# A change to a kernel

A Trainium2 kernel in raw Bass. Each change is traced through the code before it is run; then its result is given, and at the end why.

## The inputs

From the reference program:

~~~python
D_MODEL = 1024
BATCH = 1
SEQ = 512
DEPTH = 2
GRID_W = 64
CTX_LEN = 256
HEAD_DIM = 64
A_HEADS = D_MODEL // 128
A_KV_HEADS = A_HEADS // 4
A_GROUP = A_HEADS // A_KV_HEADS
B_HEADS = D_MODEL // 256
B_VDIM = 2 * HEAD_DIM
A_WIDTH = A_HEADS * HEAD_DIM
B_WIDTH = B_HEADS * B_VDIM
D_MIX = A_WIDTH + B_WIDTH
A_Q = A_HEADS * HEAD_DIM
A_KV = A_KV_HEADS * HEAD_DIM
B_QK = B_HEADS * 2 * HEAD_DIM
B_V = B_HEADS * B_VDIM
COL_SIZES = (A_Q, A_KV, A_KV, B_QK, B_QK, B_V)
D_IN = sum(COL_SIZES)
D_FF = ((8 * D_MODEL // 3 + 127) // 128) * 128
CONV_W = 3
Q_BLOCK = 128
ROPE_THETA = 10000.0
EPS = 1e-6
kernel_name = "hybrid_gqa_diffattn_convffn_dit"
_drawn_inputs = setup_inputs
def setup_inputs(seed: int = 0) -> dict:
    key = jax.random.key(seed)
    ks = jax.random.split(key, 24)
    f32 = jnp.float32
    nrm = lambda k, shape, s: jax.random.normal(k, shape, f32) * s
    return {
        "x": nrm(ks[0], (BATCH, SEQ, D_MODEL), 1.0),
        "c": nrm(ks[1], (BATCH, D_MODEL), 1.0),
        "ctx": nrm(ks[2], (BATCH, CTX_LEN, D_MODEL), 1.0),
        "c_ctx": nrm(ks[3], (D_MODEL,), 1.0),
        "w_ada": nrm(ks[4], (DEPTH, D_MODEL, 6 * D_MODEL), 0.3 * D_MODEL ** -0.5),
        "b_ada": nrm(ks[5], (DEPTH, 6 * D_MODEL), 0.02),
        "g_attn": 1.0 + nrm(ks[6], (DEPTH, D_MODEL), 0.02),
        "w_in": nrm(ks[7], (DEPTH, D_MODEL, D_IN), D_MODEL ** -0.5),
        "g_qa": 1.0 + nrm(ks[8], (DEPTH, HEAD_DIM), 0.02),
        "g_ka": 1.0 + nrm(ks[9], (DEPTH, HEAD_DIM), 0.02),
        "lam_q1": nrm(ks[10], (DEPTH, HEAD_DIM), 0.1),
        "lam_k1": nrm(ks[11], (DEPTH, HEAD_DIM), 0.1),
        "lam_q2": nrm(ks[12], (DEPTH, HEAD_DIM), 0.1),
        "lam_k2": nrm(ks[13], (DEPTH, HEAD_DIM), 0.1),
        "g_sub": 1.0 + nrm(ks[14], (DEPTH, B_VDIM), 0.02),
        "w_o": nrm(ks[15], (DEPTH, D_MIX, D_MODEL), D_MIX ** -0.5),
        "g_ffn": 1.0 + nrm(ks[16], (DEPTH, D_MODEL), 0.02),
        "w_up": nrm(ks[17], (DEPTH, D_MODEL, 2 * D_FF), D_MODEL ** -0.5),
        "conv_w": nrm(ks[18], (DEPTH, CONV_W, 2 * D_FF), CONV_W ** -0.5),
        "conv_b": nrm(ks[19], (DEPTH, 2 * D_FF), 0.02),
        "w_down": nrm(ks[20], (DEPTH, D_FF, D_MODEL), D_FF ** -0.5),
        "g_final": 1.0 + nrm(ks[21], (D_MODEL,), 0.02),
    }
def setup_inputs(seed=0):
    import zlib
    import numpy as np
    out = dict(_drawn_inputs(seed))
    spreads = {}
    factors = {'g_attn': 8.0,
     'g_qa': 8.0,
     'g_ka': 8.0,
     'lam_q1': 8.0,
     'lam_k1': 8.0,
     'lam_q2': 4.483,
     'lam_k2': 3.747,
     'g_sub': 8.0,
     'g_ffn': 8.0,
     'conv_b': 8.0,
     'g_final': 2.742}
    for name, (base, spread) in spreads.items():
        noise = np.random.default_rng([zlib.crc32(name.encode()), seed]).standard_normal(out[name].shape)
        drawn = base * np.exp(spread * noise) if base else spread * noise
        out[name] = __import__('jax').numpy.asarray(drawn.astype(out[name].dtype))
    for name, factor in factors.items():
        out[name] = (out[name] * factor).astype(out[name].dtype)
    return out
~~~

## The kernel

This version passes the check below. Parts that the changes do not touch are left out, as marked.

~~~python
import math
from contextlib import ExitStack
import concourse.bass as bass
from concourse import mybir
D = 1024
DEPTH = 2
SEQ, CTX = 512, 256
TOK = SEQ + CTX
GRID_W = 64
P = 128
HD = 64
KT = D // P
A_HEADS, A_KV, B_HEADS = D // 128, D // 512, D // 256
FF_TILES = ((8 * D // 3 + 127) // 128)
EPS = 1e-6
SCALE = HD ** -0.5
# ... lines 17 to 19 left out
UNIT_K = 2
IN_UNITS = KT // UNIT_K
PARTS = [8, 8, FF_TILES - 16]
LAYER_UNITS = 6 * IN_UNITS + KT + 2 * FF_TILES + len(PARTS) * KT
N_UNITS = DEPTH * LAYER_UNITS
RAW, RING = 2, 4
PROBS = 8
# ... lines 27 to 33 stand in the diff
LAM_INIT = [0.8 - 0.6 * math.exp(-0.3 * l) for l in range(DEPTH)]
S_IDENT, S_ONES = 0, 128
S_COS, S_SIN = 256, 512
S_BADA = 768
S_GATTN = S_BADA + DEPTH * N_ADA
S_GFFN = S_GATTN + DEPTH * KT
S_GFIN = S_GFFN + DEPTH * KT
# ... lines 41 to 50 left out
def in_unit(l, p, c):
    return unit0(l) + (2 * p + c) * IN_UNITS
def wo_unit(l):
    return unit0(l) + 6 * IN_UNITS
def up_unit(l, part):
    return wo_unit(l) + KT + sum(2 * n + KT for n in PARTS[:part])
# ... lines 57 to 60 left out
def unit_runs(a, b):
    cuts = [a] + [c for l in range(DEPTH) for c in (unit0(l), wo_unit(l)) if a < c < b] + [b]
# ... lines 63 to 66 left out
def chunk_plan():
    plan = []
    for l in range(DEPTH):
        last = l == DEPTH - 1
        for p in range(3):
            for c in range(2):
                ch = dict(l=l, p=p, c=c, q=len(plan), unit=in_unit(l, p, c), tiles=[])
# ... lines 74 to 90 left out
                    ch["tiles"].append(dict(t=t, maps=maps, v=v, cols=cols))
# ... lines 92 to 96 left out
        for x in ch["tiles"]:
# ... lines 98 to 117 left out
def attention_plan():
# ... lines 119 to 121 left out
    for l in range(DEPTH):
        for p in range(3):
            items = []
# ... lines 125 to 154 left out
            for i, it in enumerate(items):
                T = it["T"]
# ... lines 157 to 176 left out
def backbone(nc, x_in, cc_in, small_in, lam_in, ada_in, w_in, out, x_spill):
# ... lines 178 to 180 left out
    AX = mybir.AxisListType
    chunks = chunk_plan()
    phases = attention_plan()
    def chunk_of(l, p, c):
        return chunks[6 * l + 2 * p + c]
    def phase_of(l, p):
        return phases[3 * l + p]
    base = -(-nc.sbuf_base // 64) * 64
    KB = 1024
    R_X = base
    R_H = R_X + 35 * KB
    R_QKV = R_H + 48 * KB
    R_O = R_QKV + 48 * KB
    R_W = R_O + 24 * KB
    R_TAB = R_W + 40 * KB
    R_SMALL = R_TAB + 4 * KB
    at = [R_SMALL]
    def place(name, shape, dt, offset):
        return nc.alloc_sbuf_tensor_at(name, shape, dt, offset=offset)
# ... lines 200 to 206 left out
    x_sb = place("x_sb", [P, KT, TOK], f32, R_X)
    p_sb = place("p_sb", [P, PROBS, TOK], f32, R_X)
    ptmp = place("ptmp", [P, TOK], f32, R_X + 24 * KB)
    pt_at = [R_X + 27 * KB, R_X + 31 * KB, R_TAB]
    pt_hi = [place(f"pt_hi{i}", [P, SEQ], f32r, pt_at[i]) for i in range(TURNS)]
    pt_lo = [place(f"pt_lo{i}", [P, SEQ], f32r, pt_at[i] + 2 * KB) for i in range(TURNS)]
    raw = place("raw", [P, 6, CHUNK], f32, R_X)
    raw_10 = place("raw_10", [P, 6, CHUNK], f32, R_O + 12 * KB)
    raw_20 = place("raw_20", [P, 4, CHUNK], f32, R_O + 18 * KB)
    raw_20c = place("raw_20c", [P, 2, CHUNK], f32, R_TAB)
    rawsq = place("rawsq", [P, 6, CHUNK], f32, R_X + 9 * KB)
    split = place("split", [P, 2, 10, 2, HD], f32, R_X + 18 * KB)
    rope1 = place("rope1", [P, 6, HD], f32, R_X + 28 * KB)
    rope2 = place("rope2", [P, 6, HD], f32, R_X + 28 * KB + 1536)
    roped = place("roped", [P, 2, 6, HD], f32, R_X + 31 * KB)
    c_bc = place("c_bc", [P, 2, D], f32, R_X + 24 * KB)
    sqsum = place("sqsum", [P, TOK], f32, R_X + 32 * KB)
    h_hi = place("h_hi", [P, KT, TOK], f32r, R_H)
    h_lo = place("h_lo", [P, KT, TOK], f32r, R_H + 24 * KB)
    y_sb = place("y_sb", [P, KT, SEQ], f32, R_H)
    osq = place("osq", [P, 2, TOK], f32, R_H)
    dgo = place("dgo", [P, 4, P], f32, R_H + 6 * KB)
    qk = place("qk", [P, 12, TOK], f32r, R_QKV)
    v_hi = place("v_hi", [P, 6, 256], f32r, R_QKV + 36 * KB)
    v_lo = place("v_lo", [P, 6, 256], f32r, R_QKV + 42 * KB)
    oh = place("oh", [P, KT, TOK], f32r, R_QKV)
    ol = place("ol", [P, KT, TOK], f32r, R_QKV + 24 * KB)
    a_hi = place("a_hi", [P, 8, TOK], f32r, R_QKV)
    a_lo = place("a_lo", [P, 8, TOK], f32r, R_QKV + 24 * KB)
    o_sb = place("o_sb", [P, KT, TOK], f32, R_O)
    conv_g = place("conv_g", [P, TOK], f32, R_O)
    conv_v = place("conv_v", [P, TOK], f32, R_O + 3 * KB)
    sqt = place("sqt", [P, 2, TOK], f32, R_O)
    ht = place("ht", [P, 2, TOK], f32, R_O + 6 * KB)
# ... lines 241 to 246 stand in the diff
    w_hi = place("w_hi", [P, RING, UNIT], f32r, R_W + 8 * KB)
    w_lo = place("w_lo", [P, RING, UNIT], f32r, R_W + 24 * KB)
    tabs = place("tabs", [P, 4, 4, HD], f32, R_TAB)
    sm = small("sm", [P, S_END])
    mod = small("mod", [P, 2, DEPTH * N_ADA])
    ada_sum = small("ada_sum", [P, 2, 4])
# ... lines 253 to 260 left out
    head_ss = small("head_ss", [P, 36])
    head_sd = small("head_sd", [P, 36])
    head_r = small("head_r", [P, 36])
    nb = small("nb", [P, 8])
    rs = small("rs", [P, 8])
    ri = small("ri", [P, 8])
    rl = small("rl", [P, 8])
# ... lines 268 to 273 stand in the diff
        if (ch["p"], ch["c"]) == (2, 0):
            return raw_20[:, t, :] if t < 4 else raw_20c[:, t - 4, :]
        return raw[:, t, :]
    ident = sm[:, S_IDENT:S_IDENT + P]
    ones = sm[:, S_ONES:S_ONES + P]
    ctx = ExitStack()
    with ctx:
        ps = ctx.enter_context(nc.psum_tensor("ps", [P, 8, 512], f32))
# ... lines 282 to 285 left out
        c_loaded = sem("c_loaded")
        c_ready = sem("c_ready")
        ada_loaded = [sem("ada_loaded0"), sem("ada_loaded1")]
        first_ada_loaded = [sem(f"first_ada_loaded{i}") for i in range(FIRST_ADA // ADA_GROUP)]
        ada_used = sem("ada_used")
# ... lines 291 to 301 left out
        split_lo_done = sem("split_lo_done")
# ... lines 303 to 315 left out
        pv_done = sem("pv_done")
# ... lines 317 to 343 left out
        class Steps:
            def __init__(self, eng, s):
                self.eng, self.s, self.n, self.i, self.per, self.k = eng, s, 0, 0, 0, 0
            def mark(self, ins):
                self.k += 1
                ins.then_inc(self.s, 1)
# ... lines 350 to 362 left out
        def wait_unit(e, c, i=0):
            l, r = divmod(c, LAYER_UNITS)
            done_in = l * 6 + min(r, 6 * IN_UNITS) // IN_UNITS
            if r < 6 * IN_UNITS and r % IN_UNITS == IN_UNITS - 1:
                e.wait_ge(acc_done, chunks[l * 6 + r // IN_UNITS]["tiles"][-1]["acc"] + 1)
# ... lines 368 to 375 left out
        def norm_counts(j):
            tiles = sum(n_tiles(g) for g in norms[:j])
            hs = sum(len(g) * KT for g in norms[:j])
            return tiles, hs
# ... lines 380 to 392 left out
        @block.sync
        def _(sp):
            def load_unit(c, i=0, first=False):
                if not first:
                    sp.wait_ge(w_lo_done, 4 * i + (c - RAW + 1))
                n = unit_width(c)
                sp.dma_start(w_raw[:, c % RAW, 0:n], w_in[4 * i + c, :, 0:n]).then_inc(w_loaded[c % RAW], 16)
# ... lines 400 to 408 stand in the diff
                    with sp.Fori(0, (d - c) // RING) as i:
                        for j in range(RING):
                            load_unit(c + j, i)
            load_c()
            sp.dma_start(sm[:, :], small_in).then_inc(small_loaded, 16)
            sp.dma_start(lamv[:, :, :, :].rearrange("p l a k -> p (l a k)"), lam_in).then_inc(small_loaded, 16)
            for g in range(FIRST_ADA // ADA_GROUP):
                a = slice(g * ADA_GROUP, (g + 1) * ADA_GROUP)
                sp.dma_start(ada_first[:, a, :], ada_in[a, :, :].rearrange("a p k -> p a k")) \
                    .then_inc(first_ada_loaded[g], 16)
            sp.dma_start(x_sb[:, :, :], x_in).then_inc(x_loaded, 16)
            for n in range(RING):
                load_unit(n, first=n < RAW)
            a = FIRST_ADA
            for j in range(2):
                load_ada(a + j, first=True)
            for j in range(RING):
                load_unit(RING + j)
# ... lines 427 to 433 stand in the diff
                b = slice(g * ADA_GROUP, (g + 1) * ADA_GROUP)
# ... lines 435 to 452 stand in the diff
                with sp.Fori(0, n // 2) as i:
                    for j in (0, 2):
                        for unit in (u + j, u + j + 1):
                            load_unit(unit, i)
                        for tile in (a + j, a + j + 1):
                            load_ada(tile, i)
                a += 2 * n
                u = down_unit(0, part) + RING
                if part == 1:
                    units(u, u + KT)
                else:
                    for j in range(KT):
                        load_unit(u + j)
                        if part == 0 or j % 2 == 0:
                            load_ada(a)
                            a += 1
            assert a == DEPTH * N_ADA
            units(down_unit(0, len(PARTS) - 1) + KT + RING, N_UNITS)
        @block.gpsimd
        def _(pool):
# ... lines 473 to 477 left out
            def units(a, b):
                for c, d in unit_runs(a, b):
                    with pool.Fori(0, (d - c) // RING) as i:
                        for j in range(RING):
                            split_unit(c + j, i)
# ... lines 483 to 485 left out
            for l in range(DEPTH):
                for at_step, (what, p, *c) in enumerate(LAYER_STEPS):
                    if what == "project":
                        if LAYER_STEPS[at_step + 1][0] == "attend":
                            upto = in_unit(l, p, c[0]) + IN_UNITS + RING
                            units(done, upto)
                            done = upto
                        continue
                    for kind, s in phase_of(l, p)["order"]:
# ... lines 495 to 500 left out
                        nc.gpsimd.tensor_tensor(buf, buf, ri[:, sid % 8:sid % 8 + 1].broadcast_to([P, k]),
                                                ALU.mult).then_inc(scaled_done, 1)
# ... lines 503 to 523 left out
        def _(pe):
# ... lines 525 to 544 left out
            def turn_tile(x, last_item=None):
                if "tile" not in x:
                    return
                pe.wait_ge(split_lo_done, x["his"])
                for g, b, m, store in x["groups"]:
                    if g >= 2:
                        pe.wait_ge(qk_stored, g - 1)
                    if last_item is not None:
                        pe.wait_ge(pt_lo_done, last_item["T"][-1]["tid"] + 1)
# ... lines 554 to 560 left out
            def project(l, p, c):
# ... lines 562 to 564 left out
                for u in range(IN_UNITS):
# ... lines 566 to 570 left out
                    for x in ch["tiles"]:
                        t = x["t"]
                        if u == 0:
                            if last_item is not None:
                                if t == 0:
                                    pe.wait_ge(exp_done, last_item["S"][-1]["sid"] + 1)
                                elif t == 4:
                                    pe.wait_ge(pt_lo_done, last_item["T"][-1]["tid"] + 1)
                            elif prev:
                                pe.wait_ge(acc_copied, [y["acc"] for y in prev["tiles"] if y["t"] <= t][-1] + 1)
# ... lines 581 to 592 left out
                        for x in prev["tiles"][2 * u - 2:2 * u]:
                            turn_tile(x, last_item if x["t"] == 0 else None)
                if (p, c) == (2, 1):
                    for x in ch["tiles"]:
                        turn_tile(x)
            def attend(l, p):
                ph = phase_of(l, p)
                a, b = chunk_of(l, p, 0), chunk_of(l, p, 1)
                stored_all = [x["groups"][-1][0] + 1 for ch in (a, b) for x in ch["tiles"] if "tile" in x][-1]
# ... lines 602 to 605 left out
                pe.wait_ge(acc_copied, left["tiles"][-1]["acc"] + 1)
                for kind, s in ph["order"]:
                    it = s["item"]
                    if kind == "S":
# ... lines 610 to 618 left out
                        while k0 < it["k1"]:
                            k1 = min(k0 + 512, it["k1"])
                            at0 = k0 - it["k0"]
                            dst = ps[:, 2 * (sid % 2) + at0 // 512, 0:k1 - k0]
# ... lines 623 to 626 left out
                    elif kind == "T":
                        tid, j = s["tid"], s["j"]
                        if j == 0:
                            wait_probs(pe, it)
                        if tid >= TURNS:
                            pe.wait_ge(pt_lo_done, tid - TURNS + 1)
# ... lines 633 to 636 left out
                    else:
                        tid, j = s["tid"], s["j"]
# ... lines 639 to 641 left out
                        pe.wait_ge(pt_lo_done, tid + 1)
# ... lines 643 to 646 left out
                        mm.then_inc(pv_done, 1)
# ... lines 648 to 683 left out
            for l in range(DEPTH):
# ... lines 685 to 690 left out
                first = wo_unit(l)
# ... lines 692 to 711 left out
        def _(act):
            A = nc.scalar.activation
            step = Steps(act, act_step)
            def unit_hi(c, i=0):
# ... lines 716 to 720 left out
                A(w_hi[:, c % RING, 0:n], w_raw[:, c % RAW, 0:n], ACT.Copy).then_inc(w_hi_done, 1)
            def stats_sd(s, cols, width, n):
# ... lines 723 to 728 left out
                A(n_sd[:, 0:cols], ps[:, 5, 0:cols], ACT.Sqrt, bias=eps[:, :], scale=1.0 / width).then_inc(sd_done, 1)
# ... lines 730 to 743 left out
            def square_x(d, j, groups, i=0):
                T = groups[-1][1]
# ... lines 746 to 748 left out
                A(sqt[:, d % 2, 0:T], x_sb[:, 4 * i + d, 0:T], ACT.Square).then_inc(sq_done, 1)
            def tile_hi(ch, x):
                if x["v"]:
                    s0, n = x["v"]
                    act.wait_ge(acc_copied, x["acc"] + 1)
                    if n == 2:
                        src = raw_of(ch, x["t"])[:, s0 * HD:(s0 + 2) * HD].rearrange("p (k d) -> p k d", k=2) \
                            .unsqueeze(2).broadcast_to([P, 2, 2, HD])
                        dst = v_hi[:, x["t"], :].rearrange("p (k a d) -> p k a d", k=2, a=2)
                    else:
                        src = raw_of(ch, x["t"])[:, s0 * HD:(s0 + n) * HD]
                        dst = v_hi[:, x["t"], :]
                    A(dst, src, ACT.Copy).then_inc(v_hi_done, 1)
# ... lines 762 to 768 left out
                for s0, n, kind, _ in x["maps"]:
                    u = roped[:, i, s0:s0 + n, :]
                    if kind == "q":
                        ins = A(split[:, i, b:b + n, 0, :].bitcast(f32r), u, ACT.Copy, scale=SCALE)
                        b += n
                    else:
                        dst = split[:, i, b:b + 2 * n:2, :, :].bitcast(f32r)
                        ins = A(dst, u.unsqueeze(2).broadcast_to([P, n, 2, HD]), ACT.Copy)
                        b += 2 * n
                    ins.then_inc(split_hi_done, 1)
            def tile_store(x):
                for g, b, m, store in x.get("groups", []):
                    act.wait_ge(qk_turned, g + 1)
                    A(qk[:, store:store + m, x["t"] * P:(x["t"] + 1) * P],
                      ps[:, 6 + g % 2, 0:m * P].rearrange("p (m t) -> p m t", m=m), ACT.Copy).then_inc(qk_stored, 1)
            tiles = [x for ch in chunks for x in ch["tiles"] if "tile" in x]
            for n, x in enumerate(tiles):
                if n >= 2:
                    x["prev2"] = tiles[n - 2]["groups"][-1][0] + 1
            def chunk_copies(ch):
                q, l, p, c = ch["q"], ch["l"], ch["p"], ch["c"]
                for x in ch["tiles"]:
                    act.wait_ge(acc_done, x["acc"] + 1)
                    if (p, c) == (0, 1):
                        y = ch["prev"]["tiles"][x["t"]]
                        if "tile" in y:
# ... lines 795 to 800 stand in the diff
                    full = [x for x in ch["tiles"] if x["cols"][1] == CHUNK]
                    act.wait_ge(acc_copied, ch["tiles"][-1]["acc"] + 1)
                    n = len(full)
                    ins = A(rawsq[:, 0:n, :], raw[:, 0:n, :], ACT.Square)
                    if n < len(ch["tiles"]):
                        ins = A(rawsq[:, n:, 0:256], raw[:, n:6, 0:256], ACT.Square)
                    ins.then_inc(raw_squared, 1)
            def head_sd_step(ch):
                if ch["p"] == 0:
                    k = 2 * ch["l"] + ch["c"]
                    act.wait_ge(head_ss_done, k + 1)
                    n = 36 if len(ch["tiles"]) == 6 else 24
                    A(head_sd[:, 0:n], head_ss[:, 0:n], ACT.Sqrt, bias=eps[:, :], scale=1.0 / HD) \
                        .then_inc(head_sd_done, 1)
            def project(l, p, c):
                ch = chunk_of(l, p, c)
# ... lines 817 to 822 stand in the diff
                    if u == IN_UNITS - 1:
                        for x in xs:
                            tile_hi(prev, x)
                            tile_store(x)
                        chunk_copies(ch)
                        unit_hi(n + RING)
                    else:
# ... lines 830 to 834 left out
                if (p, c) == (2, 1):
                    for x in ch["tiles"]:
                        tile_hi(ch, x)
                        tile_store(x)
            def attend(l, p):
                waiting = []
                def exponentials(s):
# ... lines 842 to 844 left out
                    if m == 0:
                        dst = p_sb[:, it["slots"][s["qi"]], 0:k]
                        before = it["freed_by"][s["qi"]]
                        if before:
                            act.wait_ge(turned, before["T"][-1]["tid"] + 1)
                    else:
                        dst = ptmp[:, 0:k]
# ... lines 852 to 854 left out
                    A(dst, src, ACT.Exp, bias=nb[:, sid % 8:sid % 8 + 1],
                      accum_out=rs[:, sid % 8:sid % 8 + 1]).then_inc(exp_done, 1)
                for kind, s in phase_of(l, p)["order"]:
# ... lines 858 to 862 left out
                    elif kind == "T":
# ... lines 864 to 866 left out
                        tid = s["tid"]
                        nq = it["t1"] - it["t0"]
                        act.wait_ge(turned, tid + 1)
                        if s["buf_before"] is not None:
                            act.wait_ge(pv_done, s["buf_before"] + 1)
                        A(pt_hi[s["buf"]][:, 0:nq], ps[:, 4 + tid % TURNS, 0:nq], ACT.Copy).then_inc(pt_hi_done, 1)
                        while waiting:
                            exponentials(waiting.pop(0))
                    elif s["j"] == len(it["T"]) - 1:
                        while waiting:
                            exponentials(waiting.pop(0))
                        act.wait_ge(pv_done, s["tid"] + 1)
                        nq = it["t1"] - it["t0"]
                        if p == 0:
                            r = slice(HD * (it["h"] % 2), HD * (it["h"] % 2) + HD)
                            A(o_sb[r, it["h"] // 2, it["t0"]:it["t1"]], ps[r, 7, 0:nq], ACT.Copy).then_inc(o_done, 1)
                        else:
                            A(o_sb[:, 4 + 2 * (p - 1) + it["h"], it["t0"]:it["t1"]], ps[:, 7, 0:nq], ACT.Copy) \
                                .then_inc(o_done, 1)
            act.wait_ge(c_loaded, 16)
            A(c_bc[:, :, :], c_bc[:, :, :], ACT.Silu).then_inc(c_ready, 1)
# ... lines 888 to 890 left out
            A(lamw[:, :], lamw[:, :], ACT.Exp).then_inc(lam_exp, 1)
# ... lines 892 to 895 left out
            for l in range(DEPTH):
                groups = token_groups(l)
                T = groups[-1][1]
                for what, *args in LAYER_STEPS:
                    (project if what == "project" else attend)(l, *args)
                last_item = phase_of(l, 2)["items"][-1]
                act.wait_ge(pv_done, last_item["T"][-1]["tid"] + 1)
# ... lines 903 to 907 left out
                def output_hi(k):
                    for g, (t0, t1) in enumerate(groups):
                        A(oh[:, k, t0:t1], o_sb[:, k, t0:t1], ACT.Copy).then_inc(o_hi_done, 1)
                act.wait_ge(o_done, last_item["id"] + 1)
                for b in range(B_HEADS):
                    if b >= 2:
                        act.wait_ge(ss_done, 1 + (B_HEADS + 2) * l + b - 1)
                    A(osq[:, b % 2, 0:T], o_sb[:, 4 + b, 0:T], ACT.Square).then_inc(osq_done, 1)
                    if b >= 1:
                        output_hi(b - 1)
                output_hi(B_HEADS - 1)
                stats_sd(("sub", l), B_HEADS * n_tiles(groups), B_HEADS * 32, l)
                for k in range(4, KT):
# ... lines 921 to 927 stand in the diff
                    unit_hi(wo_unit(l) + d + RING)
                    square_x(d, 2 * l + 1, groups)
                norm_hi(2 * l + 1)
                for part, n in enumerate(PARTS):
                    pair0 = l * FF_TILES + sum(PARTS[:part])
                    A(act_scrap[:, :], sm[:, 0:1], ACT.Silu)
                    def pairs(i, part=part, pair0=pair0, groups=groups, T=T, l=l):
                        for half in range(2):
                            for gv, buf in enumerate((conv_g, conv_v)):
# ... lines 937 to 940 left out
                                for g, (t0, t1) in enumerate(groups):
                                    ins = A(buf[:, t0:t1], ps[:, 2 * (c % 4) + g, 0:t1 - t0], ACT.Identity,
                                            bias=sm[:, bass.ds(8 * i + (wcol + 3), 1)],
                                            scale=sm[:, bass.ds(8 * i + (wcol + 1), 1)])
                                ins.then_inc(conv_started, 1)
                                unit_hi(c + RING, i)
                            act.wait_ge(bank_read, 4 * i + (evac_index(up_unit(l, part) + 2 * half) + 1))
                            A(conv_g[:, 0:T], conv_g[:, 0:T], ACT.Silu).then_inc(silu_done, 1)
                            act.wait_ge(prod_done, 2 * i + (pair0 + half + 1))
                            A(a_hi[:, 2 * i + half, 0:T], conv_g[:, 0:T], ACT.Copy).then_inc(a_hi_done, 1)
# ... lines 951 to 970 left out
        def _(dve):
            V = nc.vector
            step = Steps(dve, dve_step)
            def ada_tile(c, streams, i, dst):
                if isinstance(i, int) and c < FIRST_ADA:
                    dve.wait_ge(first_ada_loaded[c // ADA_GROUP], 16)
                    w = ada_first[:, c, :]
                elif isinstance(i, int) and MID_ADA <= c < MID_END:
                    dve.wait_ge(first_ada_loaded[(c - MID_ADA) // ADA_GROUP], 32)
                    w = ada_first[:, c - MID_ADA, :]
# ... lines 981 to 991 stand in the diff
                    else:
                        step(ins)
            def ada_straight(a, b, streams=2):
                for c in range(a, b):
                    ada_tile(c, streams, 0, lambda s: mod[:, s, c:c + 1])
            def add_bias(a, b, streams=2):
                dve.wait_ge(ada_used, b)
                for s in range(streams):
                    step(V.tensor_tensor(mod[:, s, a:b], mod[:, s, a:b], sm[:, S_BADA + a:S_BADA + b], ALU.add))
            def norm_gains(gs, scale_at, gain, streams=2):
                for s in range(streams):
                    step(V.scalar_tensor_tensor(gs[:, s, :], mod[:, s, scale_at:scale_at + KT], 1.0,
                                                sm[:, gain:gain + KT], ALU.add, ALU.mult))
            cos = sm[:, S_COS:S_COS + 4 * HD].rearrange("p (t d) -> p t d", t=4)
            sin = sm[:, S_SIN:S_SIN + 4 * HD].rearrange("p (t d) -> p t d", t=4)
            def rope_tables(l):
                for n, col in enumerate((S_GQ, S_GK)):
                    g = sm[:, col + l * HD:col + (l + 1) * HD]
                    step(V.tensor_tensor(tabs[:, 2 * n, :, :], cos, g.unsqueeze(1).broadcast_to([P, 4, HD]), ALU.mult))
                    gv = g.rearrange("p (a b d) -> p a b d", a=2, b=2)
                    for t in range(4):
                        sv = sm[:, S_SIN + t * HD:S_SIN + (t + 1) * HD].rearrange("p (a b d) -> p a b d", a=2, b=2)
                        ov = tabs[:, 2 * n + 1, t, :].rearrange("p (a b d) -> p a b d", a=2, b=2)
                        for b in range(2):
                            step(V.tensor_tensor(ov[:, :, b, :], sv[:, :, b, :], gv[:, :, 1 - b, :], ALU.mult))
# ... lines 1017 to 1020 left out
            def diag(s, k):
# ... lines 1022 to 1025 left out
                V.tensor_scalar(dg[:, k % 4, :], ident, n_r[:, k:k + 1], None, ALU.mult).then_inc(diag_done, 1)
            def add_squares(d, j, groups, i=0):
                T = groups[-1][1]
                dve.wait_ge(sq_done, 4 * i + (KT * j + d + 1))
                if not (isinstance(i, int) and d == 0):
                    dve.wait_ge(sqsum_done, KT * j + d)
                    V.tensor_tensor(sqsum[:, 0:T], sqsum[:, 0:T], sqt[:, d % 2, 0:T], ALU.add).then_inc(sqsum_done, 1)
                else:
                    V.tensor_copy(sqsum[:, 0:T], sqt[:, d % 2, 0:T]).then_inc(sqsum_done, 1)
            def norm(j):
# ... lines 1036 to 1046 left out
                def lo(k, g):
                    t0, t1 = groups[g]
                    dve.wait_ge(h_hi_done, hs + k * len(groups) + g + 1)
                    V.scalar_tensor_tensor(h_lo[:, k, t0:t1], ht[:, k % 2, t0:t1], mod[:, g, l * N_ADA + sh + k:l * N_ADA + sh + k + 1],
                                           h_hi[:, k, t0:t1].bitcast(f32), ALU.add, ALU.subtract).then_inc(h_lo_done, 1)
                dve.wait_ge(spread_done, stat_base(s) + nt)
                for k in range(KT):
                    for g, (t0, t1) in enumerate(groups):
                        scale = sm[:, S_GFIN + k:S_GFIN + k + 1] if final else gs[:, g, k:k + 1]
                        if final:
                            dst, done = y_sb[:, k, t0:t1], y_done
                        else:
                            dst, done = ht[:, k % 2, t0:t1], ht_done
                            if k >= 2:
                                dve.wait_ge(h_lo_done, hs + (k - 2) * len(groups) + g + 1)
                        V.scalar_tensor_tensor(dst, x_sb[:, k, t0:t1], scale, ps[:, 6 + g, 0:t1 - t0],
                                               ALU.mult, ALU.mult).then_inc(done, 1)
# ... lines 1064 to 1069 left out
            def head_norms(ch):
                k = 2 * ch["l"] + ch["c"]
                dve.wait_ge(raw_squared, k + 1)
                nt = len(ch["tiles"])
                rows = [(0, nt, 0, 6)] if ch["tiles"][-1]["cols"][1] == CHUNK else [(0, 4, 0, 6), (4, 6, 0, 4)]
# ... lines 1075 to 1078 left out
                for n, (a, b, s0, s1) in enumerate(rows):
                    ins = V.tensor_reduce(ssv[:, a:b, s0:s1], sq[:, a:b, s0:s1, :], AX.X, ALU.add)
                    if n == len(rows) - 1:
                        ins.then_inc(head_ss_done, 1)
# ... lines 1083 to 1085 left out
            def rope_tile(ch, x):
# ... lines 1087 to 1089 left out
                if x["tile"] >= 2:
                    dve.wait_ge(split_lo_done, x["prev2_his"])
                p = ch["p"]
                last = len(x["maps"]) - 1
                for n, (s0, m, kind, _) in enumerate(x["maps"]):
# ... lines 1095 to 1098 left out
                    dst = roped[:, i, s0:s0 + m, :]
                    if t >= SEQ // P:
                        if p == 0:
                            col = (S_GQ if kind == "q" else S_GK) + ch["l"] * HD
                            ins = V.tensor_tensor(dst, src, sm[:, col:col + HD].unsqueeze(1).broadcast_to([P, m, HD]),
                                                  ALU.mult)
                        else:
                            ins = V.tensor_copy(dst, src)
                    else:
# ... lines 1108 to 1122 left out
                        ins = V.tensor_tensor(dst, r1, rope2[:, s0:s0 + m, :], ALU.add)
                    if n == last:
                        ins.then_inc(rope_done, 1)
                    else:
                        step.mark(ins)
            def tile_lo(x):
                i = x["tile"] % 2
                b = 0
                for n, (s0, m, kind, _) in enumerate(x["maps"]):
                    dve.wait_ge(split_hi_done, x["his"] - len(x["maps"]) + n + 1)
                    u = roped[:, i, s0:s0 + m, :]
                    if kind == "q":
                        ins = V.scalar_tensor_tensor(split[:, i, b:b + m, 1, :], u, SCALE, split[:, i, b:b + m, 0, :],
                                                     ALU.mult, ALU.subtract)
                        b += m
                    else:
                        ins = V.tensor_tensor(split[:, i, b + 1:b + 2 * m:2, :, :],
# ... lines 1140 to 1142 left out
                    ins.then_inc(split_lo_done, 1)
            def values_lo(ch, x):
# ... lines 1145 to 1147 left out
                if n == 2:
# ... lines 1149 to 1151 left out
                    for a in range(2):
                        ins = V.tensor_tensor(lv[:, :, a, :], src, hv[:, :, a, :], ALU.subtract)
                else:
                    ins = V.tensor_tensor(v_lo[:, t, :], raw_of(ch, t)[:, s0 * HD:(s0 + n) * HD],
                                          v_hi[:, t, :].bitcast(f32), ALU.subtract)
                ins.then_inc(v_lo_done, 1)
            tiles = [x for ch in chunks for x in ch["tiles"] if "tile" in x]
            for n, x in enumerate(tiles):
                if n >= 2:
                    x["prev2_his"] = tiles[n - 2]["his"]
            def turn_chunk(ch):
# ... lines 1163 to 1166 left out
                for x in ch["tiles"]:
# ... lines 1168 to 1178 left out
            def project(l, p, c):
                ch = chunk_of(l, p, c)
                if ch["after"] is not None:
                    dve.wait_ge(pv_done, phase_of(l, ch["after"])["items"][-1]["T"][-1]["tid"] + 1)
                if ch["prev"]:
                    turn_chunk(ch["prev"])
# ... lines 1185 to 1190 stand in the diff
                def finish(s):
                    it, sid = s["item"], s["sid"]
                    k = it["k1"] - it["k0"]
                    c = slice(sid % 8, sid % 8 + 1)
                    dve.wait_ge(exp_done, sid + 1)
                    ins = V.reciprocal(ri[:, c], rs[:, c])
                    ins.then_inc(recip_done, 1)
                    if s["m"] == 1:
                        dve.wait_ge(recip_done, sid + 1)
                        step(V.tensor_scalar(rl[:, c], ri[:, c], nlam[:, l:l + 1], None, ALU.mult))
                        dve.wait_ge(scaled_done, scaled_no[sid - 1])
                        buf = p_sb[:, it["slots"][s["qi"]], 0:k]
                        V.scalar_tensor_tensor(buf, ptmp[:, 0:k], rl[:, c], buf, ALU.mult, ALU.add) \
                            .then_inc(probs_done, 1)
                def pt_rest(s):
                    tid = s["tid"]
                    nq = s["item"]["t1"] - s["item"]["t0"]
                    dve.wait_ge(pt_hi_done, tid + 1)
                    V.tensor_tensor(pt_lo[s["buf"]][:, 0:nq], ps[:, 4 + tid % TURNS, 0:nq],
                                    pt_hi[s["buf"]][:, 0:nq].bitcast(f32), ALU.subtract).then_inc(pt_lo_done, 1)
                sums, rests = [], []
                for kind, s in phase_of(l, p)["order"]:
# ... lines 1213 to 1225 left out
                    elif kind == "T":
# ... lines 1227 to 1247 left out
            dve.wait_ge(c_ready, 1)
# ... lines 1249 to 1260 left out
            for l in range(DEPTH):
                groups = token_groups(l)
                T = groups[-1][1]
# ... lines 1264 to 1275 left out
                for b in range(B_HEADS):
# ... lines 1277 to 1279 left out
                    for g, (t0, t1) in enumerate(groups):
                        ins = V.scalar_tensor_tensor(o_sb[:, 4 + b, t0:t1], o_sb[:, 4 + b, t0:t1], gsub[:, l:l + 1],
                                                     ps[:, 6 + g, 0:t1 - t0], ALU.mult, ALU.mult)
                    ins.then_inc(o_normed, 1)
# ... lines 1284 to 1286 left out
                def update(c, gate, x_col):
                    wait_unit(dve, c)
                    for g, (t0, t1) in enumerate(groups):
                        xs = x_sb[:, x_col, t0:t1]
                        ins = V.scalar_tensor_tensor(xs, ps[:, 2 * (c % 4) + g, 0:t1 - t0],
                                                     mod[:, g, l * N_ADA + gate + x_col:l * N_ADA + gate + x_col + 1],
                                                     xs, ALU.mult, ALU.add)
                    ins.then_inc(bank_read, 1)
                dve.wait_ge(x_loaded, 16 * (l + 2))
                for d in range(KT):
                    update(wo_unit(l) + d, 2 * KT, d)
# ... lines 1298 to 1305 stand in the diff
                norm(2 * l + 1)
                for part, n in enumerate(PARTS):
                    pair0 = l * FF_TILES + sum(PARTS[:part])
                    ada0 = 5 * KT + 2 * sum(PARTS[:part]) + (KT if part else 0)
                    def pairs(i, part=part, pair0=pair0, l=l, groups=groups, T=T, ada0=ada0):
                        for half in range(2):
                            for gv, buf in enumerate((conv_g, conv_v)):
# ... lines 1313 to 1315 left out
                                for tap in range(2):
                                    w = wcol + 2 * tap
                                    for g, (t0, t1) in enumerate(groups):
                                        dst = buf[:, t0 + 1:t1] if tap == 0 else buf[:, t0:t1 - 1]
# ... lines 1320 to 1322 left out
                                        ins = V.scalar_tensor_tensor(dst, src, sm[:, bass.ds(8 * i + w, 1)], dst,
                                                                     ALU.mult, ALU.add)
                                        if tap == 0 or g < len(groups) - 1:
                                            step.mark(ins)
                                    if tap == 0:
                                        step.wait()
                                ins.then_inc(bank_read, 1)
                            dve.wait_ge(silu_done, 2 * i + (pair0 + half + 1))
                            dve.wait_ge(bank_read, 4 * i + (evac_index(c) + 1))
                            V.tensor_tensor(conv_g[:, 0:T], conv_g[:, 0:T], conv_v[:, 0:T], ALU.mult) \
                                .then_inc(prod_done, 1)
                            dve.wait_ge(a_hi_done, 2 * i + (pair0 + half + 1))
                            V.tensor_tensor(a_lo[:, 2 * i + half, 0:T], conv_g[:, 0:T],
                                            a_hi[:, 2 * i + half, 0:T].bitcast(f32), ALU.subtract).then_inc(a_lo_done, 1)
# ... lines 1337 to 1341 left out
                        if l == 0:
                            dve.wait_ge(ada_used, 4 * i + (ada0 + 4))
# ... lines 1344 to 1368 left out
def kernel(x, c, ctx, c_ctx, w_ada, b_ada, g_attn, w_in, g_qa, g_ka, lam_q1, lam_k1, lam_q2, lam_k2,
# ... lines 1370 to 1378 left out
    def tiles(w):
# ... lines 1380 to 1441 left out
~~~

## The check

Each version is built for the chip and then run in the instruction-level simulator with its race detector on. The run must end, and the outputs must be finite and agree with the reference within bounds. A version can fail by a data race, a semaphore race, a deadlock, NaN or inf, wrong values, a read of memory that it has not written, or a refusal by the build. The simulator fills memory that was never written with NaN and refuses most reads of bytes that still belong to an earlier tile.

## Change 1, to the kernel above

~~~diff
--- before.py
+++ after.py
@@ -27,7 +27,7 @@
 TURNS = 3
 FIRST_ADA = 2 * KT
 ADA_GROUP = 2
-MID_ADA, MID_END = 3 * KT, 3 * KT + 12
+MID_ADA, MID_END = 4 * KT, 5 * KT
 LAYER_STEPS = [("project", 0, 0), ("project", 0, 1), ("project", 1, 0), ("attend", 0),
                ("project", 1, 1), ("project", 2, 0), ("attend", 1), ("project", 2, 1), ("attend", 2)]
 LEADS = 4
@@ -241,6 +241,9 @@
     ada_first = place("ada_first", [P, FIRST_ADA, D], f32, R_H)
     ada_b = [place(f"ada_b{i}", [P, D], f32, R_O + (14 + 4 * i) * KB) for i in range(2)]
     ada_junk = place("ada_junk", [P, D], bf16, R_O + 12 * KB)
+    c_inner = place("c_inner", [P, 2, D], f32, R_X + 9 * KB)
+    ada_inner = [place("ada_inner0", [P, D], f32, R_O + 12 * KB), place("ada_inner1", [P, D], f32, R_TAB)]
+    junk_inner = place("junk_inner", [P, D], bf16, R_O + 16 * KB)
     dgn = place("dgn", [P, 4, P], f32, R_O + 22 * KB)
     lamv = place("lamv", [P, DEPTH, 4, HD], f32, R_O)
     w_raw = place("w_raw", [P, RAW, UNIT], f32, R_W)
@@ -268,6 +271,8 @@
     n_sd = small("n_sd", [P, 24])
     n_r = small("n_r", [P, 24])
     assert at[0] <= nc.sbuf_usable_end, (at[0], nc.sbuf_usable_end)
+    def is_inner(c, i=0):
+        return isinstance(i, int) and 3 * KT <= c < 4 * KT
     def raw_of(ch, t):
         if (ch["p"], ch["c"]) == (1, 0):
             return raw_10[:, t, :]
@@ -400,9 +405,10 @@
             def load_ada(c, i=0, first=False):
                 if not first:
                     sp.wait_ge(ada_used, 4 * i + (c - 1))
-                sp.dma_start(ada_b[c % 2][:, :], ada_in[4 * i + c, :, :]).then_inc(ada_loaded[c % 2], 16)
-            def load_c():
-                sp.dma_start(c_bc[:, :, :].rearrange("p a k -> p (a k)"),
+                dst = ada_inner if is_inner(c, i) else ada_b
+                sp.dma_start(dst[c % 2][:, :], ada_in[4 * i + c, :, :]).then_inc(ada_loaded[c % 2], 16)
+            def load_c(dst=c_bc):
+                sp.dma_start(dst[:, :, :].rearrange("p a k -> p (a k)"),
                              cc_in.partition_broadcast(P)).then_inc(c_loaded, 16)
             def units(a, b):
                 for c, d in unit_runs(a, b):
@@ -427,7 +433,16 @@
                 if j:
                     load_ada(a + 2 * j)
                     load_ada(a + 2 * j + 1)
-            units(2 * RING, wo_unit(0) + RING)
+            u = in_unit(0, 2, 0)
+            units(2 * RING, u + RING)
+            sp.wait_ge(pv_done, phase_of(0, 0)["items"][-1]["T"][-1]["tid"] + 1)
+            load_c(c_inner)
+            sp.wait_ge(split_lo_done, chunk_of(0, 1, 0)["tiles"][-1]["his"])
+            for j in range(RING):
+                load_ada(3 * KT + 2 * j, first=j == 0)
+                load_ada(3 * KT + 2 * j + 1, first=j == 0)
+                load_unit(u + RING + j)
+            units(u + 2 * RING, wo_unit(0) + RING)
             sp.wait_ge(o_lo_done, sub_oh[1])
             load_c()
             def load_mid(g):
@@ -435,18 +450,12 @@
                 a = slice(MID_ADA + g * ADA_GROUP, MID_ADA + (g + 1) * ADA_GROUP)
                 sp.dma_start(ada_first[:, b, :], ada_in[a, :, :].rearrange("a p k -> p a k")) \
                     .then_inc(first_ada_loaded[g], 16)
-            groups = (MID_END - MID_ADA) // ADA_GROUP
-            load_mid(0)
-            load_mid(1)
-            for d in range(KT):
+            for g in range((MID_END - MID_ADA) // ADA_GROUP):
+                load_mid(g)
+                if g:
+                    load_unit(wo_unit(0) + RING + g - 1)
+            for d in range(g, KT):
                 load_unit(wo_unit(0) + RING + d)
-                if d + 2 < groups:
-                    load_mid(d + 2)
-                elif d == groups - 2:
-                    load_ada(MID_END, first=True)
-                    load_ada(MID_END + 1, first=True)
-            for a in range(MID_END + 2, 5 * KT):
-                load_ada(a)
             a = 5 * KT
             for part, n in enumerate(PARTS):
                 u = up_unit(0, part) + RING
@@ -795,6 +804,8 @@
                             act.wait_ge(rope_done, y["tile"] + 1)
                         if y["v"]:
                             act.wait_ge(v_lo_done, y["vn"] + 1)
+                    if l == 0 and (p, c) == (2, 0) and x["t"] == 4:
+                        act.wait_ge(ada_used, 4 * KT)
                     c0, c1 = x["cols"]
                     A(raw_of(ch, x["t"])[:, c0:c1], ps[:, x["t"], c0:c1], ACT.Copy).then_inc(acc_copied, 1)
                 if p == 0:
@@ -817,6 +828,9 @@
                 prev = ch["prev"]
                 for u in range(IN_UNITS):
                     n = ch["unit"] + u
+                    if l == 0 and (p, c) == (2, 0) and u == 1:
+                        act.wait_ge(c_loaded, 32)
+                        A(c_inner[:, :, :], c_inner[:, :, :], ACT.Silu).then_inc(c_ready, 1)
                     if prev and u == 0:
                         head_sd_step(prev)
                     xs = prev["tiles"][2 * u - 2:2 * u] if prev and u > 0 else []
@@ -921,7 +935,7 @@
                     act.wait_ge(o_normed, sub_sq[l] + k - 3)
                     output_hi(k)
                 if l == 0:
-                    act.wait_ge(c_loaded, 32)
+                    act.wait_ge(c_loaded, 48)
                     A(c_bc[:, :, :], c_bc[:, :, :], ACT.Silu).then_inc(c_ready, 1)
                 for d in range(KT):
                     act.wait_ge(bank_read, evac_index(wo_unit(l) + d) + 1)
@@ -981,11 +995,12 @@
                 else:
                     loads = c - FIRST_ADA if c < MID_ADA else c - FIRST_ADA - (MID_END - MID_ADA)
                     dve.wait_ge(ada_loaded[c % 2], 32 * i + 16 * (loads // 2 + 1))
-                    w = ada_b[c % 2][:, :]
+                    w = (ada_inner if is_inner(c, i) else ada_b)[c % 2][:, :]
+                silu_c, junk = (c_inner, junk_inner) if is_inner(c, i) else (c_bc, ada_junk)
                 if not isinstance(i, int) or c > 0:
                     dve.wait_ge(ada_used, 4 * i + c)
                 for s in range(streams):
-                    ins = V.tensor_tensor_reduce(ada_junk[:, :], w, c_bc[:, s, :], 1.0, 0.0, ALU.mult, ALU.add,
+                    ins = V.tensor_tensor_reduce(junk[:, :], w, silu_c[:, s, :], 1.0, 0.0, ALU.mult, ALU.add,
                                                  dst(s))
                     if s == streams - 1:
                         ins.then_inc(ada_used, 1)
@@ -1185,6 +1200,9 @@
                 elif l == 0:
                     ada_straight(2 * KT, 3 * KT)
                     add_bias(2 * KT, 3 * KT)
+                if l == 0 and (p, c) == (2, 0):
+                    dve.wait_ge(c_ready, 2)
+                    ada_straight(3 * KT, 4 * KT)
                 if (p, c) == (2, 1):
                     turn_chunk(ch)
             def attend(l, p):
@@ -1298,8 +1316,8 @@
                     add_squares(d, 2 * l + 1, groups)
                     if l == 0:
                         if d == 0:
-                            dve.wait_ge(c_ready, 2)
-                        ada_straight(3 * KT + 2 * d, 3 * KT + 2 * d + 2)
+                            dve.wait_ge(c_ready, 3)
+                        ada_straight(MID_ADA + d, MID_ADA + d + 1)
                 if l == 0:
                     add_bias(3 * KT, 5 * KT)
                     norm_gains(gs2, 4 * KT, S_GFFN)
~~~

### Trace

1. The hunks in diff order.
 - `MID_ADA, MID_END` go from (24, 36) to (32, 40).
 - New placements: `c_inner` at R_X+9K..17K, `ada_inner0` at R_O+12K..16K, `ada_inner1` at R_TAB (4 KiB), `junk_inner` at R_O+16K..18K.
 - `is_inner`: ada tiles 24..31 with an integer `i`.
 - `load_ada` and `load_c` choose their destination.
 - SP: the `units` run is cut at `in_unit(0,2,0)+RING`. Then come waits on `pv_done` and `split_lo_done`, `load_c(c_inner)`, and four rounds of two ada loads and one unit load.
 - SP: the mid loads become four groups, with unit loads between them.
 - ACT: a wait on `ada_used` >= 32 before copying tile 4 of chunk (2,0); a Silu of `c_inner` at u == 1 of that project; `c_loaded` 32 becomes 48 later.
 - DVE: `ada_tile` picks buffers; `ada_straight(24, 32)` runs in project (2,0); the output-projection loop does one ada tile per d and waits `c_ready` 3.

2. Memory of `c_inner`. `p_sb` slots 3..5 cover R_X+9K..18K and are used in attend 0. SP waits for the last `pv_done` of phase 0 before loading, which is after the transposes that read those slots. `raw` ends at R_X+9K and `split` begins at 18K. `rawsq` is written only under `if p == 0`. The next writer is ACT's exp in attend 1, and ACT has by then waited `ada_used` >= 32. Closed.

3. Memory of the R_O and R_TAB buffers. `raw_10` covers R_O+12K..21K and is read by the rope of chunk (1,0); SP waits `split_lo_done` for that chunk's last tile, which follows those reads. The chunk holds 384 columns of q and k, with the values in c = 1, so no value copy reads `raw_10`. `pt_hi[2]` and `pt_lo[2]` at R_TAB are covered by `pv_done`. `raw_20c` at R_TAB is guarded by the new wait at `x["t"] == 4`. `o_sb[:, 4]` and `[:, 5]` (R_O+12K..18K) are written in attend 1, after ACT's wait. Whether any unseen line reads `tabs` for p > 0 is not printed, but attend 0 already overwrites that space. Orderings hold if every stream advances.

4. Load counts. For c = 24, `loads` = 8, so DVE waits `ada_loaded[0]` >= 16*5 = 80; tiles 16, 18, 20 and 22 gave 64, and tile 24 gives 80. For c = 31, `loads` = 15: 16*8 = 128, and the odd tiles 17..31 are eight loads. For c = 40, `loads` = 40-16-8 = 16: 144, the ninth even load. Mid tiles 32..39 use groups 0..3 and wait for 32, the second load on each semaphore. Counts agree.

5. Mid loop on SP: g = 0 loads group 0; g = 1, 2, 3 load units +0, +1, +2; then `range(3, 8)` loads +3..+7. All eight units appear once. The mid tiles fill R_H up to 32 KiB, less than the 48 KiB before. `c_ready` goes 1, 2, 3 and `c_loaded` 16, 32, 48, in step. Nothing wrong here.

6. Does the cut of the unit stream let SP reach its waits? Count units from `unit0(0)` as 0: `IN_UNITS` = 8/2 = 4, so project (1,1) consumes 12..15, (2,0) consumes 16..19, and u = 16. `units(2*RING, u + RING)` issues loads through 19. Load 19 waits `w_lo_done` >= 18, reached in project (1,1), which follows attend 0. So the `pv_done` wait is met. During project (1,1), ACT needs units 16..19 for `unit_hi(n + RING)`, and these loads precede the new waits. Its tile splits for (1,0) then complete and `split_lo_done` is met. No hang in this part.

7. Now the four rounds. Round j = 0: tiles 24 and 25 load with `first=True`, so no `ada_used` wait, then `load_unit(20)` waits `w_lo_done` >= 19, which comes as unit 18 is split. Round j = 1: `load_ada(26)` is not first and executes `sp.wait_ge(ada_used, 4 * i + (c - 1))`, so >= 25. At that time `ada_used` is 24: tiles 0..23 are done. `load_ada(27)` needs 26. Only afterwards does SP issue `load_unit(21)`. Can `ada_used` reach 25 before unit 21 is needed?

8. DVE's stream for project (2,0): `turn_chunk(ch["prev"])` with prev = (1,1), then `dve.wait_ge(c_ready, 2)` and `ada_straight(24, 32)`. The turn covers all of (1,1)'s tiles; the `tile_lo` it needs has `dve.wait_ge(split_hi_done, ...)` per map, for each tile up to t = 5. The body of `turn_chunk` is mostly left out, but the splits of (1,1) belong to it, since the PE turns chunk (1,1) in the same project by `turn_tile(x, ...)` on `prev`, waiting `split_lo_done`.

9. ACT's stream for project (2,0): `xs = prev["tiles"][2 * u - 2:2 * u]`, so u = 1 gives tiles 0, 1; u = 2 gives 2, 3; u = 3 gives 4, 5. With n = 16 + u, `unit_hi(n + RING)` takes unit 20 at u = 0, 21 at u = 1, 22 at u = 2, 23 at u = 3. The u < 3 branch's body is left out; the u = 3 branch prints `unit_hi(n + RING)`, and the ring must move one unit per u, so unit 21 is split before u = 2 begins. Whatever the order inside u = 1, `tile_hi` for tiles 2..5 lies behind `unit_hi(21)`, which reads `w_raw` after unit 21's load.

10. Joining these: SP holds `load_unit(21)` behind `ada_used` >= 26. DVE holds tile 24 behind `turn_chunk` of (1,1), which needs `split_hi_done` for tiles 2..5. ACT holds those splits behind `unit_hi(21)`, which needs SP's load of unit 21. The cycle is SP → DVE → ACT → SP. The Trainium skill's architecture page says each engine runs its own instruction stream and synchronizes only through semaphores, so SP's wait stops every later load on SP.

11. Could another stream issue unit 21 or let DVE go ahead? `load_unit` exists only on SP. The first `units` run ends at 19 and the second begins at u + 8 = 24. DVE's new block stands after the `turn_chunk` call, unconditionally. The Silu at u = 1 is satisfied by `c_inner`'s load, so `c_ready` 2 does arrive, yet DVE has not reached that wait. Nothing opens the cycle.

12. Weighing: addresses and counts check out, and the ring of waits in step 10 stands on every schedule, in project (2,0) of layer 0, before any later new access can matter. The forecast is a hang there, with the one reservation that the u < 3 ACT body is not printed.

Verdict before the run: it deadlocks (chance of passing: 4 in 100).

### Result

The version deadlocked.

~~~text
DeadlockException: Deadlock detected!
simulate(): machine quiescent with 11 timeline(s) still parked — deadlock:
  Core 0: ACT waits for SP, SP waits for DVE, DVE waits for ACT.
  The program has branches, so an instruction said to be still to come may never run.
  Core 0: ACT is stuck at I-9466 (Activation, kernel.py:730): w_loaded1 (Sem116) is 160 and must be >= 176. SP I-218 (DMACopy, kernel.py:404) would add 16, but comes 2 instructions after I-214, where SP is stuck; 27 more instructions would add to it.
  Core 0: SP is stuck at I-214 (DMACopy, kernel.py:409): ada_used (Sem114) is 24 and must be >= 25. DVE I-16346 (ISA, kernel.py:1003) would add 1, but comes 21 instructions after I-12850, where DVE is stuck; 39 more instructions would add to it.
  Core 0: DVE is stuck at I-12850 (TensorTensor, kernel.py:1170): v_hi_done (Sem128) is 8 and must be >= 9. ACT I-9472 (Activation, kernel.py:770) would add 1, but comes 3 instructions after I-9466, where ACT is stuck; 27 more instructions wo
~~~

## Trying a fix

Step 10 found this cycle. ACT's line, `w_loaded1` 160 against 176, is unit 21, slot 1's eleventh load; SP's is `load_ada(26)`, 24 against 25; DVE's is `v_hi_done` 8 against 9, still inside `turn_chunk`. Units 21 and 22 must load before any `ada_used` wait.

~~~diff
--- before.py
+++ after.py
@@ -439,8 +439,10 @@
             load_c(c_inner)
             sp.wait_ge(split_lo_done, chunk_of(0, 1, 0)["tiles"][-1]["his"])
+            for j in range(2):
+                load_ada(3 * KT + j, first=True)
             for j in range(RING):
-                load_ada(3 * KT + 2 * j, first=j == 0)
-                load_ada(3 * KT + 2 * j + 1, first=j == 0)
                 load_unit(u + RING + j)
+            for j in range(2, KT):
+                load_ada(3 * KT + j)
             units(u + 2 * RING, wo_unit(0) + RING)
             sp.wait_ge(o_lo_done, sub_oh[1])
~~~

Units 20 to 23 wait only for `w_lo_done` up to 22, so ACT reaches the last splits, DVE leaves `turn_chunk`, and tiles 26 to 31 follow its counts. ACT's wait for 32 stands after those splits, so it closes. Load totals and parities stay. The risk is a race in the new buffers, which the hang hid; the printed waits order them, though left-out lines could still read those bytes. Chance of passing: 84 in 100.

The patched version passed the check.

The run confirms that the hang is gone and that none of the new buffers raises a race; the patched version was not run on a chip. The patch cures the fault. It gives up the change's alternation of tile and unit loads: tile 26 now stands behind unit 23. "before any `ada_used` wait" in the cause is too wide: `load_ada(25)` without `first=True` would wait for 24, which is already met.

## Why change 1 failed

SP runs its own instructions in order, so a load behind an unmet wait is not issued; the message places unit 21's load, I-218, after I-214, where SP is stuck. Before the change the single run `units(2 * RING, wo_unit(0) + RING)` put no `ada_used` wait between these unit loads.

A chip would be harmed too: the Trainium skill's hang page lists unsatisfiable semaphore waits as a cause of hangs (not run).

The trace in hindsight. Steps 7 to 10 decided it, and they hold.

Step 10 named `split_hi_done` for tiles 2..5. That need is real, but the wait at which DVE stood was for `v_hi_done`, the value copy of tile 2 in the same `tile_hi`.

Step 8 rested on the left-out body of `turn_chunk`, and step 9 on the left-out ACT branch for u < 3. The result bears out both: ACT stopped at unit 21 with two (1,1) tiles copied, and DVE stopped before its first inner tile. Steps 2 to 5, on addresses and counts, were tested in full only when the patched version passed.

To carry over. When loads of a second stream are interleaved on one DMA-issuing queue, check for each wait added before a load whether the engine that would meet it depends, through any other engine, on a load further down that same queue.
